# A change to a kernel

A Trainium2 kernel in raw Bass. Each change is traced through the code before it is run; then its result is given, and at the end why.

## The inputs

From the reference program:

~~~python
D_MODEL = 1024
BATCH = 1
SEQ = 2048
DEPTH = 1
D_MIX = D_MODEL
ATTN_WIDTH = D_MIX // 2
SSM_WIDTH = D_MIX - ATTN_WIDTH
QK_NOPE_DIM = 128
QK_ROPE_DIM = 64
V_HEAD_DIM = 128
N_ATTN_HEADS = ATTN_WIDTH // V_HEAD_DIM
Q_RANK = D_MODEL // 4
KV_RANK = D_MODEL // 8
ROPE_THETA = 10000.0
Q_BLOCK = 128
SSM_GROUP_CH = 16
SSM_GROUPS = SSM_WIDTH // SSM_GROUP_CH
SSM_STATE = 64
DT_MIN = 1e-3
DT_MAX = 1e-1
EPS = 1e-6
SPLITS = (Q_RANK, KV_RANK, QK_ROPE_DIM, ATTN_WIDTH, SSM_WIDTH, SSM_WIDTH)
D_IN = sum(SPLITS)
CTX_LEN = 256
GRID_W = 64
HEAD_DIM = 64
ATTN_HEADS = 8
ATTN_KV_HEADS = 2
GQA_GROUP = ATTN_HEADS // ATTN_KV_HEADS
RET_HEADS = 4
RET_QK_DIM = 64
RET_V_DIM = 128
ATTN_WIDTH_2 = ATTN_HEADS * HEAD_DIM
RET_WIDTH = RET_HEADS * RET_V_DIM
MIX_WIDTH = ATTN_WIDTH_2 + RET_WIDTH
PROJ_SIZES = (ATTN_WIDTH_2, ATTN_KV_HEADS * HEAD_DIM, ATTN_KV_HEADS * HEAD_DIM,
              RET_HEADS * RET_QK_DIM, RET_HEADS * RET_QK_DIM, RET_WIDTH, RET_WIDTH)
N_GROUPS = 4
def setup_inputs(seed=0):
    out = dict(first_inputs(seed))
    for name, value in second_inputs(seed + 1).items():
        if name != "x":
            out[name + "_2"] = value
    return out
def setup_inputs(seed=0):
    import zlib
    import numpy as np
    out = dict(_drawn_inputs(seed))
    spreads = {}
    factors = {'s5_lam_re': 64.0,
     'b_glu': 8.0,
     'ctx_2': 4.735,
     'c_ctx_2': 4.066,
     'b_ada_2': 6.044,
     'norm1_g_2': 5.173,
     'attn_q_norm_2': 8.0,
     'attn_k_norm_2': 8.0,
     'ret_gn_g_2': 8.0,
     'ret_gn_b_2': 8.0,
     'norm2_g_2': 4.031,
     'moe_b_grp_2': 8.0,
     'moe_b_exp_2': 27.973}
    for name, (base, spread) in spreads.items():
        noise = np.random.default_rng([zlib.crc32(name.encode()), seed]).standard_normal(out[name].shape)
        drawn = base * np.exp(spread * noise) if base else spread * noise
        out[name] = jnp.asarray(drawn.astype(out[name].dtype))
    for name, factor in factors.items():
        out[name] = (out[name] * factor).astype(out[name].dtype)
    return out
~~~

## The kernel

This version passes the check below. Parts that the changes do not touch are left out, as marked.

~~~python
import math
from contextlib import ExitStack
import numpy as np
import concourse.bass as bass
from concourse import mybir
F32 = mybir.dt.float32
I32 = mybir.dt.int32
F32R = mybir.dt.float32r
ALU = mybir.AluOpType
ACT = mybir.ActivationFunctionType
AX_X = mybir.AxisListType.X
ds = bass.ds
P = 128
BANK = 512
DM = 1024
KC = DM // P
SEQ = 2048
# ... lines 18 to 27 left out
NCH = SEQ // T8
# ... lines 29 to 36 left out
class Tile:
    def __init__(self, i, b, n):
        self.i, self.b, self.n, self.first = i, b, n, isinstance(i, int) and i == 0
    def before(self):
        return Tile(self.i - 1, 1 - self.b, self.n if self.b else self.n - 1)
    def tokens(self):
        return ds(self.i * P, P)
def tile_at(i):
    return Tile(i, i % 2, i // 2)
def tiles(eng, n, body, last=1, up=None):
# ... lines 47 to 70 left out
class Kit:
    def __init__(self, nc, ctx, stage, spent):
        self.nc, self.ctx, self.stage, self.sems = nc, ctx, stage, []
# ... lines 74 to 80 left out
        for sem in self.cleared:
            self.nc.release_semaphore(sem)
        self.spent.extend(self.sems)
    def sb(self, name, shape, dt=F32):
        return self.ctx.enter_context(self.nc.sbuf_tensor(f"{self.stage}_{name}", shape, dt))
    def ps(self, name, shape=(P, BANK), dt=F32):
        return self.ctx.enter_context(self.nc.psum_tensor(f"{self.stage}_{name}", list(shape), dt))
    def sem(self, name):
        self.sems.append(self.nc.alloc_semaphore(f"{self.stage}_{name}"))
        return self.sems[-1]
# ... lines 91 to 109 left out
HG = GB // 2
# ... lines 111 to 113 left out
def project_u(nc, I, D, C, E):
# ... lines 115 to 117 left out
    PIECES = 4
# ... lines 119 to 122 left out
    with ExitStack() as ctx:
# ... lines 124 to 154 left out
        S = {n: k.sem(n) for n in names}
        w_loaded = [k.sem(f"w_loaded{n}") for n in range(PIECES)]
        x_loaded, h_stored, gs_stored = ([k.sem(f"{n}{b}") for b in range(2)] for n in ("x_loaded", "h_stored", "gs_stored"))
        block = ctx.enter_context(nc.Block())
# ... lines 159 to 162 left out
        def _(sp):
            w_view = I["w_in"].rearrange("(k p) n -> p k n", p=P)
            def load_x(t):
                if t >= 2:
                    sp.wait_ge(S["hT_ps"], 2 * (t - 1))
                sp.dma_start(X[t % 2][:], I["x"][t * P:(t + 1) * P, :]).then_inc(x_loaded[t % 2], 16)
            def load_w(n):
                at = ZC + AW + n * PC
                sp.dma_start(RAW[:, n], w_view[:, :, at:at + PC]).then_inc(w_loaded[n], 16)
# ... lines 172 to 276 left out
        def _(act):
            def square_sum(t):
                b = t % 2
                act.wait_ge(x_loaded[b], 16 * (t // 2 + 1))
# ... lines 281 to 298 left out
            def weights_high(n):
                act.wait_ge(w_loaded[n], 16)
# ... lines 301 to 371 left out
        def _(dve):
# ... lines 373 to 381 left out
            def weights_high():
                dve.wait_ge(w_loaded[0], 16)
# ... lines 384 to 410 left out
            def rope_angles():
# ... lines 412 to 419 left out
                dve.sem_inc(S["rope_reduced"], 1)
            def power_angles():
# ... lines 422 to 434 left out
                dve.sem_inc(S["powers_reduced"], 1)
                do(dve.tensor_scalar(turns[:], RN[:, :, T8], 1 / (2 * math.pi), None, ALU.mult))
            def powers():
# ... lines 438 to 441 left out
                dve.sem_inc(S["powers_spent"], 1)
# ... lines 443 to 457 left out
            def angles(m):
# ... lines 459 to 465 left out
                dve.sem_inc(S["angles_ready"], 1)
# ... lines 467 to 517 left out
def project_z(nc, I, D, C, E):
    with ExitStack() as ctx:
# ... lines 520 to 554 left out
        S = {n: k.sem(n) for n in names}
        hh_loaded, hl_loaded, ga_stored, stored = ([k.sem(f"{n}{b}") for b in range(2)] for n in ("hh_loaded", "hl_loaded", "ga_stored", "stored"))
        ga_loaded = [S["ga_loaded0"], S["ga_loaded1"]]
        block = ctx.enter_context(nc.Block())
# ... lines 559 to 648 left out
        def _(pe):
# ... lines 650 to 664 left out
            def gate(i):
# ... lines 666 to 813 left out
        def _(dve):
# ... lines 815 to 832 left out
            def combine(n, r, dst, done):
                dve.wait_ge(S["rope_a"], n)
                dve.tensor_tensor(dst[:, :, 0:half], dst[:, :, 0:half], r[:, :, 0:half], ALU.subtract)
                return dve.tensor_tensor(dst[:, :, half:RD], dst[:, :, half:RD], r[:, :, half:RD], ALU.add).then_inc(S[done], 1)
# ... lines 837 to 919 left out
def attention(nc, I, C, D, M, stage, copied, heads, dv, key_tiles, scale, nope, key_sets, sets_of_head, value_parts, parts_of_head, load_query,
              query_dmas, values, out):
    with ExitStack() as ctx:
# ... lines 923 to 926 left out
        KH, KL = ([M["keys_1"][m] if n == 1 else k.sb(f"{name}{n}", [P, nk], F32R) for n in range(len(key_sets))] for m, name in enumerate(("KH", "KL")))
# ... lines 928 to 940 left out
        PIECES = 2 * KC
# ... lines 942 to 961 left out
        S = {n: k.sem(n) for n in names}
# ... lines 963 to 965 left out
        stored = [k.sem(f"stored{b}") for b in range(2)]
        row_loaded = [k.sem(f"row_loaded{b}") for b in range(2)]
        block = ctx.enter_context(nc.Block())
        def unit(t, h):
            return t.i * heads + h
        def before(t, h):
            return (t, h - 1) if h else (t.before(), heads - 1)
# ... lines 973 to 979 left out
        def lower(eng, n, keys):
            raw = KL[n][:, keys].bitcast(F32)
            return eng.tensor_tensor(KL[n][:, keys], raw, KH[n][:, keys].bitcast(F32), ALU.subtract)
        @block.sync
        def _(sp):
            wait = waiting_sp(sp, S["sp_turn"])
            for b in range(2):
                sp.sem_inc(stored[b], 16)
            sp.sem_inc(S["row_added"], 1)
            sp.sem_inc(S["row_stored"], 16)
# ... lines 990 to 1006 left out
            def load_row(t):
                columns = ds(t.i * ROW + 2 * DM, ROW)
                sp.dma_start(row_w[t.b][:], I["w_ada"].rearrange("(k p) n -> p k n", p=P)[:, :, columns]).then_inc(row_loaded[t.b], 16)
                sp.dma_start(row_x[t.b][:].rearrange("p a n -> p (a n)"), I["row_terms"][:, ds(t.i * (3 * ROW), 3 * ROW)]).then_inc(row_loaded[t.b], 16)
            def store_row(t):
                wait(S["row_ready"], t.i + 1)
                sp.dma_start(D["gates"][:, ds(t.i * ROW, ROW)], row_out[:]).then_inc(S["row_stored"], 16)
            def load_split(t):
                if not t.first:
                    wait(S["split2_stored"], 32 * t.i)
                sp.dma_start(raw2[:], I["w_out_2"].rearrange("(k p) n -> p k n", p=P)[:, :, ds(t.i * SPLIT, SPLIT)]).then_inc(S["raw2_loaded"], 16)
            def store_split(t):
                wait(S["low2_ready"], t.i + 1)
                for part, dst in ((high2[:].bitcast(F32), D["w2h"]), (raw2[:], D["w2l"])):
                    sp.dma_start(dst.rearrange("(k p) n -> p k n", p=P)[:, :, ds(t.i * SPLIT, SPLIT)], part).then_inc(S["split2_stored"], 16)
            def tile(t):
                load_row(t)
                if not (isinstance(t.i, int) and t.i >= NT - 2):
                    wait(S["q_split"], t.i + 2)
# ... lines 1026 to 1030 left out
                if not (isinstance(t.i, int) and t.i == NT - 1):
                    wait(S["ada_multiplied"], t.i + 1)
# ... lines 1033 to 1038 left out
            def store(t):
                wait(S["o_ready"], (t.i + 1) * heads)
                sp.dma_start(out[t.tokens(), :], OB[t.b][:]).then_inc(stored[t.b], 16)
            def load_scan():
                wait(S["p_ready"], ((NT - 1) * heads + 1) * banks)
# ... lines 1044 to 1229 left out
        def _(dve):
# ... lines 1231 to 1272 left out
            def modulation(t):
                dve.wait_ge(S["ada_ps"], t.i + 1)
                dve.tensor_copy(mod[:, ds(t.i, 1), :], pC[:, 0:2].unsqueeze(1)).then_inc(S["ada_moved"], 1)
# ... lines 1276 to 1291 left out
            def tile(t):
                for h in range(heads):
# ... lines 1294 to 1305 left out
                    if any_before:
                        for g in range(4, banks):
                            move(*before(t, h), g)
                        finish(*before(t, h), (h - 1) % 2)
                if not t.first:
                    row(t.before())
# ... lines 1312 to 1355 left out
def s5(nc, I, D, C, M):
    HD2 = 2 * HG
    with ExitStack() as ctx:
        k = Kit(nc, ctx, "s5", C["spent"])
        d_col = k.sb("d_col", [P, NG])
        RING = 3
# ... lines 1362 to 1369 left out
        Y = [k.sb(f"Y{b}", [P, HG, NCH]) for b in range(2)]
# ... lines 1371 to 1374 left out
        S = {n: k.sem(n) for n in names}
        x_loaded, t_loaded = ([M[early]] + [k.sem(f"{n}{b}") for b in range(1, RING)] for n, early in (("x_loaded", "inputs_loaded"), ("t_loaded", "tables_loaded")))
        c_loaded = [k.sem(f"c_loaded{b}") for b in range(RING)]
        L_dma, y_stored = ([k.sem(f"{n}{b}") for b in range(2)] for n in ("L_dma", "y_stored"))
        block = ctx.enter_context(nc.Block())
# ... lines 1380 to 1404 left out
        def load_turn(eng, h):
# ... lines 1406 to 1408 left out
            load_inputs(eng, D, X[b], h, x_loaded[b])
# ... lines 1410 to 1414 left out
        def store_outputs(eng, h, times):
            for t in times:
                eng.dma_start(y_view[t, :, h * HG:(h + 1) * HG, :], Y[h % 2][t * GC:(t + 1) * GC, :, :]).then_inc(y_stored[h % 2], 16)
        @block.sync
        def _(sp):
# ... lines 1420 to 1430 left out
            def store(h):
                sp.wait_ge(S["y_moved"], 2 * (h + 1))
                store_outputs(sp, h, range(T8 // 2 if h == TURNS - 1 else T8))
# ... lines 1434 to 1447 left out
            for h in range(TURNS):
                if h + 1 < TURNS:
                    bands(h + 1)
                store(h)
# ... lines 1452 to 1456 left out
        def _(pe):
# ... lines 1458 to 1477 left out
            def states(h, j):
                b, r, n = h % 2, h % RING, HD2 * h + j
                if j == 0:
                    pe.wait_ge(S["w_moved"], USES * h + 4)
                    pe.wait_ge(x_loaded[r], 16 * T8 * (h // RING + 1))
# ... lines 1483 to 1531 left out
        def _(act):
# ... lines 1533 to 1546 left out
            def move_outputs(h):
                if h >= 2:
                    act.wait_ge(y_stored[h % 2], 16 * T8 * (h // 2))
                for j in range(2):
                    n = 2 * h + j
                    act.wait_ge(S["y_ps"], n + 1)
                    act.activation(Y[h % 2][:, 2 * j:2 * j + 2, :].rearrange("p a b -> p (a b)"), pY[n % 2][:], ACT.Copy).then_inc(S["y_moved"], 1)
# ... lines 1554 to 1597 left out
def waiting_sp(sp, turn):
    def wait(sem, value):
        sp.wait_ge(sem, value)
        sp.sem_inc(turn, 1)
    return wait
def mix_1(nc, I, D, C, M):
    with ExitStack() as ctx:
# ... lines 1605 to 1630 left out
        S = {n: k.sem(n) for n in names}
        loaded, x_loaded, stored, y_loaded = ([k.sem(f"{n}{b}") for b in range(2)] for n in ("loaded", "x_loaded", "stored", "y_loaded"))
        block = ctx.enter_context(nc.Block())
# ... lines 1634 to 1653 left out
        def _(sp):
            wait = waiting_sp(sp, S["turn"])
            for b in range(2):
                sp.sem_inc(stored[b], 16)
            def load(t):
                tok, b = t.tokens(), t.b
                sp.dma_start(AO[b][:], D["ao"][tok, :]).then_inc(loaded[b], 16)
                sp.dma_start(GA[b][:], D["ga"][tok, :]).then_inc(loaded[b], 16)
                sp.dma_start(GS[b][:], D["gs"].rearrange("(m p) t -> p m t", p=P)[:, :, tok]).then_inc(loaded[b], 16)
            def load_x(t):
                sp.dma_start(XT[t.b][:], I["x"][t.tokens(), :]).then_inc(x_loaded[t.b], 16)
            load_states(sp, 0, range(SM // 2))
            load(tile_at(0))
# ... lines 1667 to 1672 left out
            load(tile_at(1))
# ... lines 1674 to 1676 left out
            def store(t):
                wait(S["x1_ready"], t.i + 1)
                sp.dma_start(D["x1"][t.tokens(), :], X1[t.b][:]).then_inc(stored[t.b], 16)
            def tile(t):
                if not t.first:
                    store(t.before())
                    if not (isinstance(t.i, int) and t.i == NT - 1):
                        nxt = Tile(t.i + 1, 1 - t.b, t.n + t.b)
                        load_x(nxt)
                if not (isinstance(t.i, int) and t.i >= NT - 2):
                    wait(S["cs_ready"], t.i + 1)
                    wait(S["av_ready"], t.i + 1)
                    load(Tile(t.i + 2, t.b, t.n + 1))
# ... lines 1690 to 1697 left out
            store(tile_at(NT - 1))
# ... lines 1699 to 1701 left out
        def _(dve):
# ... lines 1703 to 1714 left out
            def add_x(t):
                dve.wait_ge(S["tmp_ready"], t.i + 1)
                dve.wait_ge(x_loaded[t.b], 16 * t.n + 16)
                dve.tensor_tensor(X1[t.b][:], X1[t.b][:], XT[t.b][:], ALU.add).then_inc(S["x1_ready"], 1)
            def gelu_inner(t):
                i = t.i
                for m in range(SM):
                    src = YS[:, m, :, ds(i * (P // T8), P // T8)].rearrange("p t c -> p c t")
# ... lines 1723 to 1736 left out
            def tile(t):
# ... lines 1738 to 1743 left out
                if more:
                    gelu_inner(Tile(i + 1, 1 - b, t.n + b))
# ... lines 1746 to 1754 left out
                if more:
                    gelu(Tile(i + 1, 1 - b, t.n + b))
# ... lines 1757 to 1763 left out
                else:
                    last_stage(t.before())
# ... lines 1766 to 1775 left out
                if not t.first:
                    add_x(t.before())
# ... lines 1778 to 1794 left out
        def _(act):
# ... lines 1796 to 1803 left out
            def tile(t):
# ... lines 1805 to 1817 left out
                if not (isinstance(i, int) and i == NT - 1):
                    gelu_tanh(Tile(i + 1, 1 - b, t.n + b))
# ... lines 1820 to 1825 left out
                else:
                    last_stage_sqrt(t.before())
# ... lines 1828 to 1851 left out
        def _(pe):
# ... lines 1853 to 1877 left out
            def tile(t):
# ... lines 1879 to 1886 left out
                if not t.first:
                    last_stage(t.before())
# ... lines 1889 to 1906 left out
EARLY = 1
def project_2(nc, I, D, C, M):
    with ExitStack() as ctx:
# ... lines 1910 to 1933 left out
        S = {n: k.sem(n) for n in names}
        x_loaded = [M["x_first_loaded"], k.sem("x_loaded1")]
        w_loaded = M["w_in_2_loaded"] + [k.sem(f"w_loaded{n}") for n in range(EARLY, len(BANKS2))]
# ... lines 1937 to 1941 left out
        block = ctx.enter_context(nc.Block())
# ... lines 1943 to 1950 left out
        def after(t):
            return Tile(t.i + 1, 1 - t.b, t.n + t.b)
# ... lines 1953 to 1970 left out
        def _(sp):
            wait = waiting_sp(sp, S["turn"])
            sp.sem_inc(S["v_stored"], 16 * V_STORES)
            sp.sem_inc(S["t_stored"], 16 * T_STORES)
            def load_x(i, b, ctx_tile=False):
                src = I["ctx"][(i - NT) * P:(i - NT + 1) * P, :] if ctx_tile else D["x1"][ds(i * P, P), :]
                sp.dma_start(X[b][:], src).then_inc(x_loaded[b], 16)
# ... lines 1978 to 1981 left out
            for n in range(EARLY, len(BANKS2)):
                lo, hi = BANKS2[n]
                sp.dma_start(low_part(n).bitcast(F32), w_view[:, :, lo:hi]).then_inc(w_loaded[n], 16)
            def store(t):
                tok = t.tokens()
                if not is_ctx(t):
                    wait(S["g_moved"], t.i + 1)
                wait(S["v_moved"], t.i + 1)
                wait(S["zk_moved"], t.i + 1)
                sp.dma_start(D["va"][tok, :], VA[:]).then_inc(S["v_stored"], 16)
                sp.dma_start(D["vr"].rearrange("(h p) x -> p h x", p=P)[:, :, ds(t.i * RV, RV)], VR[:].rearrange("p (h d) -> p h d", d=RV)).then_inc(S["v_stored"], 16)
                if not is_ctx(t):
                    sp.dma_start(D["gr"].rearrange("(h p) x -> p h x", p=P)[:, :, ds(t.i * RV, RV)], GR[:].rearrange("p (h d) -> p h d", d=RV)).then_inc(S["v_stored"], 16)
                wait(S["kr_moved"], t.i + 1)
                sp.dma_start(D["krt"].rearrange("(h p) x -> p h x", p=P)[:, :, ds(t.i * HD, HD)], KR[:].rearrange("p (h d) -> p h d", d=HD)).then_inc(S["t_stored"], 16)
                wait(S["tr_moved"], turns_before(t.i + 1) + 1)
                if is_ctx(t):
                    sp.dma_start(D["qka"][QA:QA + KA, tok], TA[:, 4, :]).then_inc(S["t_stored"], 16)
                    return
                sp.dma_start(D["qka"].rearrange("(c p) t -> p c t", p=P)[:, :, tok], TA[:]).then_inc(S["t_stored"], 16)
                qk = D["qkr"].rearrange("(c p) t -> p c t", p=P)
                sp.dma_start(qk[:, 0:2, tok], TR[:, 0:2, :]).then_inc(S["t_stored"], 16)
                sp.dma_start(qk[:, 2:4, tok], TR[:, 2:4, :]).then_inc(S["t_stored"], 16)
            def tile(t):
                if not (isinstance(t.i, int) and t.i >= NTT - 2):
                    wait(S["hT_ps"], 2 * t.i + 2)
                    load_x(t.i + 2, t.b, isinstance(t.i, int) and t.i + 2 >= NT)
                if not t.first:
                    store(t.before())
# ... lines 2011 to 2013 left out
            store(tile_at(NTT - 1))
# ... lines 2015 to 2017 left out
        def _(pe):
# ... lines 2019 to 2038 left out
            def tile(t):
                i, b = t.i, t.b
                pe.wait_ge(S["hT_ready"], i + 1)
                for n, (lo, hi) in banks_of(t).items():
# ... lines 2043 to 2057 left out
                    if n == 3 and not is_last(t):
                        transposed(after(t))
                    if n == 2 and not t.first:
                        turned(t.before())
# ... lines 2062 to 2065 left out
        def _(act):
            def square_sum(t):
                i, b = t.i, t.b
                act.wait_ge(x_loaded[b], 16 * t.n + 16)
# ... lines 2070 to 2085 left out
            def tile(t):
                i, b = t.i, t.b
                if not is_last(t):
                    square_sum(after(t))
                if not t.first:
                    heads(t.before())
                    moves(t.before())
# ... lines 2093 to 2095 left out
                if not is_last(t):
                    modulate(after(t))
# ... lines 2098 to 2114 left out
            act.sem_inc(S["tr_moved"], 1)
            def weights_high(n):
                lo, hi = BANKS2[n]
                act.wait_ge(w_loaded[n], 16)
# ... lines 2119 to 2129 left out
        def _(dve):
# ... lines 2131 to 2141 left out
            def tile(t):
# ... lines 2143 to 2145 left out
                if not t.first:
                    norm_rope(t.before())
                    if not is_ctx(t.before()):
                        gate(t.before())
                if not is_last(t):
                    normalise(after(t))
# ... lines 2152 to 2163 left out
                if not is_last(t):
                    low(after(t))
            def gate(t):
# ... lines 2167 to 2169 left out
            def norm_rope(t):
# ... lines 2171 to 2194 left out
                else:
                    shape = [P, all_h, half]
                    c = bcast(cos[:, ds(i, 1), :], shape)
                    s = bcast(sin[:, ds(i, 1), :], shape)
# ... lines 2199 to 2220 left out
def attention_2(nc, I, C, D, M):
# ... lines 2222 to 2227 left out
    RING, LAG = 6, 4
# ... lines 2229 to 2233 left out
    R = M["ret"]
    with ExitStack() as ctx:
# ... lines 2236 to 2238 left out
        KL = [k.sb(f"KL{g}", [P, NK], F32R) for g in range(HKV)]
# ... lines 2240 to 2245 left out
        PH, PL = (k.sb(n, [P, RING, QW], F32R) for n in ("PH", "PL"))
# ... lines 2247 to 2260 left out
        S = {n: k.sem(n) for n in names}
        k_loaded = [k.sem(f"k_loaded{g}") for g in range(HKV)]
        q_loaded = [k.sem(f"q_loaded{b}") for b in range(2)]
        stored = [k.sem(f"stored{b}") for b in range(2)]
        block = ctx.enter_context(nc.Block())
        @block.sync
        def _(sp):
# ... lines 2268 to 2284 left out
            for n in range(SURE, NB + 1):
                sp.dma_start(D["yb"][n * P:(n + 1) * P, :], zeros[:]).then_inc(S["yb_zeroed"], 16)
# ... lines 2287 to 2294 left out
            sp.wait_ge(S["yb_zeroed"], 16 * (NB + 1 - SURE))
# ... lines 2296 to 2526 left out
def retention(nc, I, D, C, M):
    with ExitStack() as ctx:
# ... lines 2529 to 2532 left out
        R = M["ret"]
# ... lines 2534 to 2550 left out
        S = {n: k.sem(n) for n in names}
        kv_loaded, q_loaded, g_loaded, stored = ([k.sem(f"{n}{b}") for b in range(2)] for n in ("kv_loaded", "q_loaded", "g_loaded", "stored"))
        block = ctx.enter_context(nc.Block())
# ... lines 2554 to 2575 left out
        def _(sp):
# ... lines 2577 to 2591 left out
            def store(h):
                sp.wait_ge(S["out_ready"], h + 1)
                sp.dma_start(D["ret"][h * P:(h + 1) * P, :], O[h % 2][:].rearrange("p n d -> p (n d)")).then_inc(stored[h % 2], 16)
# ... lines 2595 to 2605 left out
            for h in range(HR):
                if h + 1 < HR:
                    load_k(h + 1)
                if h >= 1:
                    store(h - 1)
# ... lines 2611 to 2818 left out
NE = NGRP * EPG
DE = 512
NL = NGRP + NE
NB = 2 * SEQ // P + NE - 1
NBT = NB + 3
# ... lines 2824 to 2827 left out
def mix_2(nc, I, D, C, M):
    with ExitStack() as ctx:
        k = Kit(nc, ctx, "m2", C["spent"])
        w_r, b_r, gate = k.sb("w_r", [P, KC, NL]), k.sb("b_r", [P, NL]), k.sb("gate", [P, DM])
# ... lines 2832 to 2848 left out
        S = {n: k.sem(n) for n in names}
        loaded, a_loaded, x_loaded, stored = ([k.sem(f"{n}{b}") for b in range(2)] for n in ("loaded", "a_loaded", "x_loaded", "stored"))
        block = ctx.enter_context(nc.Block())
        def is_last(t):
            return isinstance(t.i, int) and t.i == NT - 1
        def after(t):
            return Tile(t.i + 1, 1 - t.b, t.n + t.b)
# ... lines 2856 to 2859 left out
        def _(sp):
            wait = waiting_sp(sp, S["turn"])
            for b in range(2):
                sp.sem_inc(stored[b], 32)
            def load(t):
                b = t.b
                sp.dma_start(RT[b][:].rearrange("p (h d) -> p h d", d=RV), D["ret"].rearrange("(h p) x -> p h x", p=P)[:, :, ds(t.i * RV, RV)]).then_inc(loaded[b], 16)
# ... lines 2867 to 2869 left out
            def load_x(t):
                sp.dma_start(X1[t.b][:], D["x1"][t.tokens(), :]).then_inc(x_loaded[t.b], 16)
            load(tile_at(0))
            load_attention(tile_at(0))
            load(tile_at(1))
            load_attention(tile_at(1))
            load_x(tile_at(0))
            for row, dst in enumerate((gate, shift, scale)):
# ... lines 2878 to 2883 left out
            def store(t):
                wait(S["xh_ready"], t.i + 1)
                sp.dma_start(D["x2"][t.tokens(), :], X2[t.b][:]).then_inc(stored[t.b], 16)
                sp.dma_start(D["h"][t.tokens(), :], XH[t.b][:]).then_inc(stored[t.b], 16)
            def tile(t):
                if not (isinstance(t.i, int) and t.i >= NT - 2):
                    wait(S["ct_ps"], t.i + 1)
                    load(Tile(t.i + 2, t.b, t.n + 1))
                if not t.first:
                    store(t.before())
                    if not (isinstance(t.i, int) and t.i == NT - 1):
                        load_x(Tile(t.i + 1, 1 - t.b, t.n + t.b))
                if not (isinstance(t.i, int) and t.i >= NT - 2):
                    wait(S["a_split"], t.i + 1)
                    load_attention(Tile(t.i + 2, t.b, t.n + 1))
            tiles(sp, NT, tile, last=3)
            store(tile_at(NT - 1))
# ... lines 2901 to 2903 left out
        def _(pe):
# ... lines 2905 to 2929 left out
            def tile(t):
# ... lines 2931 to 2937 left out
                for h in range(2):
# ... lines 2939 to 2943 left out
                    if h == 0:
                        if i >= 2:
                            logits(t.before().before())
                        if not is_last(t):
                            branches_transposed(after(t))
                mm.then_inc(S["m_ps"], 1)
                if not t.first:
                    transposed(t.before())
# ... lines 2952 to 2958 left out
        def _(act):
# ... lines 2960 to 2973 left out
            def tile(t):
                i, b = t.i, t.b
                if not is_last(t):
                    branches_moved(after(t))
                if not t.first:
                    modulate(t.before())
# ... lines 2980 to 2990 left out
        def _(dve):
# ... lines 2992 to 3001 left out
            def tile(t):
                i, b = t.i, t.b
                if not is_last(t):
                    branches_split(after(t))
                if i >= 2:
                    logits(t.before().before())
                dve.wait_ge(S["m_ps"], i + 1)
                dve.wait_ge(stored[b], 32 * t.n + 32)
                dve.tensor_tensor(X2[b][:], pM[b][:].rearrange("p a b -> p (a b)"), gate[:], ALU.mult).then_inc(S["gated"], 1)
                dve.wait_ge(S["gated"], i + 1)
                dve.wait_ge(x_loaded[b], 16 * t.n + 16)
# ... lines 3013 to 3022 left out
            def logits(t):
                dve.wait_ge(S["l_ps"], t.i + 1)
                dve.tensor_tensor(M["logits"][:, ds(t.i, 1), :], pL[:, 0:NL].unsqueeze(1), b_r[:].unsqueeze(1), ALU.add).then_inc(S["l_moved"], 1)
# ... lines 3026 to 3029 left out
def gather(pool, D, M, i):
    pool.indirect_dma_start(out=M["XG"][i % 2][:], out_offset=None, in_=D["h"],
                            in_offset=bass.IndirectOffsetOnAxis(ap=M["slots"][:, i:i + 1], axis=0),
                            bounds_check=SEQ - 1, oob_is_err=False).then_inc(M["rows_gathered"][i % 2], 16)
def dispatch(nc, I, D, C, M):
    with ExitStack() as ctx:
# ... lines 3036 to 3048 left out
        cnt, nblk, last, start = (k.sb(n, [P, NE]) for n in "cnt nblk last start".split())
# ... lines 3050 to 3054 left out
        in_block = k.sb("in_block", [P, 2 * NT, NB + 1], F32R)
# ... lines 3056 to 3059 left out
        S = {n: k.sem(n) for n in names}
        block = ctx.enter_context(nc.Block())
# ... lines 3062 to 3071 left out
        def _(sp):
# ... lines 3073 to 3075 left out
            for n in ("gate", "up"):
                src = I["moe_w_" + n].rearrange("e (p k) n -> p e (k n)", p=P)
                sp.dma_start(M["W"][n][0][:].unsqueeze(1), src[:, ds(first, 1), :]).then_inc(M["first_loaded"][n], 16)
# ... lines 3079 to 3088 left out
        def _(pe):
# ... lines 3090 to 3097 left out
            for q in range(4):
                pe.wait_ge(S["rows_in"], q + 1)
                for j in range(8 * q, 8 * q + 8):
                    mm = pe.matmul(ps[:, 0:NB + 1], in_row[:, j, :], in_block[:, j, :], start=j == 0, stop=j == 2 * NT - 1)
            mm.then_inc(S["listed"], 1)
        @block.vector
        def _(dve):
# ... lines 3105 to 3171 left out
            shape = [P, 2 * NT, NB + 1]
            tt(in_block[:], bcast(flat(of_block).unsqueeze(2), shape), bcast(blocks_c[:, 0:NB + 1].unsqueeze(1), shape), ALU.is_equal)
            for n in range(2):
                d = dve.tensor_tensor(in_block[:, n * NT:(n + 1) * NT, :], in_block[:, n * NT:(n + 1) * NT, :],
                                      bcast(token[:].unsqueeze(2), [P, NT, NB + 1]), ALU.mult)
# ... lines 3177 to 3187 left out
            do(dve.tensor_copy(M["pairs_in_use"][:], pairs[:]))
            do(dve.memset(M["slots"][:, NB + 1:NBT], SEQ))
            dve.wait_ge(S["listed"], 1)
            dve.tensor_scalar(M["slots"][:, 0:NB + 1], ps[:, 0:NB + 1], float(SEQ), None, ALU.add).then_inc(S["slots_ready"], 1)
# ... lines 3192 to 3198 stand in the diff
        kinds = ("gate", "up", "down")
        W = M["W"]
        WH = {n: k.sb(f"{n}_high", [P, KC * DE], F32R) for n in kinds}
# ... lines 3202 to 3206 left out
        Y = [k.sb(f"Y{b}", [P, DM]) for b in range(2)]
        pT = k.ps("pT", (P, 2, BANK))
        pG, pU, pH = k.ps("pG"), k.ps("pU"), k.ps("pH")
        pD = k.ps("pD", (P, 2, BANK))
        names = "turn t_ps xt_high xt_low g_ps u_ps th_ready silu_ready hh_ready ht_ps ht_high ht_low d_ps y_ready".split()
        S = {n: k.sem(n) for n in names}
# ... lines 3213 to 3219 stand in the diff
                "down": I["moe_w_down"].rearrange("e (p k) n -> p e (k n)", p=P)}
        def after(t):
            return Tile(t.i + 1, 1 - t.b, t.n + t.b)
        def raw(n, t):
            return W[n][t.b if n == "up" else 0]
        def raw_loaded(n, t):
            return (w_loaded["up"][t.b], 16 * t.n + 16) if n == "up" else (w_loaded[n][0], 16 * t.i + 16)
        @block.sync
        def _(sp):
            wait = waiting_sp(sp, S["turn"])
            for b in range(2):
                sp.sem_inc(stored[b], 16)
            def load(n, t, free=None):
                e = sp.value_load(M["block_expert"][0:1, ds(t.i, 1)], min_val=0, max_val=NE - 1)
                changed = M["block_new2" if n == "up" else "block_new"]
                new = None if isinstance(t.i, int) and t.i < len(W[n]) else sp.value_load(changed[0:1, ds(t.i, 1)], min_val=0, max_val=1)
                if free is not None:
                    wait(w_low[n], free)
                sp.dma_start(raw(n, t)[:].unsqueeze(1), view[n][:, ds(e, 1), :], cond=new).then_inc(raw_loaded(n, t)[0], 16)
            def store(t):
                wait(S["y_ready"], t.i + 2)
                sp.dma_start(D["yb"][ds(t.i * P, P), :], Y[t.b][:]).then_inc(stored[t.b], 16)
            for n in ("gate", "up"):
                sp.wait_ge(M["first_loaded"][n], 16)
                sp.sem_inc(w_loaded[n][0], 16)
            load("gate", tile_at(1), 1)
            def tile(t):
                i = t.i
                load("down", t, None if t.first else i)
                load("up", after(t), None if t.first else i)
                if not t.first:
                    store(t.before())
                load("gate", Tile(i + 2, t.b, t.n + 1), i + 2)
            def skipped(j):
                wait(S["t_ps"], 2 * j + 3)
                sp.sem_inc(S["t_ps"], 2)
            pairs = tiles_in_use(sp, *in_use, tile, skipped)
            last = last_in_use(pairs)
            wait(w_loaded["gate"][0], 16 * last.i + 48)
            wait(w_low["gate"], last.i + 2)
            load_residual(sp, D, M, 0)
            wait(w_loaded["up"][0], 16 * pairs + 32)
            wait(w_loaded["up"][1], 16 * pairs + 16)
            wait(w_low["up"], last.i + 1)
            load_residual(sp, D, M, 1)
            load_residual(sp, D, M, 2)
            wait(w_loaded["down"][0], 16 * last.i + 16)
# ... lines 3267 to 3281 stand in the diff
                pe.wait_ge(x_loaded[t.b], 16 * t.n + 16)
                for c in range(KC):
                    tr = pe.transpose(pT[:, c // 4, (c % 4) * P:(c % 4 + 1) * P], XG[t.b][:, c * P:(c + 1) * P], C["ident"][:])
# ... lines 3285 to 3294 left out
            def down(t):
# ... lines 3296 to 3298 left out
                pe.wait_ge(S["y_ready"], i + 1)
# ... lines 3300 to 3310 left out
            def tile(t):
                i = t.i
                pe.wait_ge(S["xt_high"], i + 1)
                pe.wait_ge(w_high["gate"], i + 1)
                if not t.first:
                    pe.wait_ge(S["silu_ready"], i)
                gate_up(t, pG, "gate", XH, WH, first=True)
                if not t.first:
                    hidden_transposed(t.before())
                pe.wait_ge(S["xt_low"], i + 1)
                transposed(after(t))
                gate_up(t, pG, "gate", XL, WH)
                pe.wait_ge(w_low["gate"], i + 1)
                gate_up(t, pG, "gate", XH, WL, last=True).then_inc(S["g_ps"], 1)
                if not t.first:
                    down(t.before())
# ... lines 3327 to 3331 left out
            pe.sem_inc(S["d_ps"], 1)
# ... lines 3333 to 3337 left out
        def _(act):
            def high(n, t):
                act.wait_ge(*raw_loaded(n, t))
                act.activation(WH[n][:], raw(n, t)[:], ACT.Copy).then_inc(w_high[n], 1)
# ... lines 3342 to 3345 left out
                act.wait_ge(S["ht_ps"], t.i + 1)
                act.wait_ge(S["d_ps"], t.i + 1)
                act.activation(HTH[:].rearrange("p a b -> p (a b)"), pH[:], ACT.Copy).then_inc(S["ht_high"], 1)
            def results(t):
                act.wait_ge(stored[t.b], 16 * t.n + 16)
                act.wait_ge(S["d_ps"], t.i + 2)
                act.activation(Y[t.b][:], pD[:].rearrange("p a b -> p (a b)"), ACT.Copy).then_inc(S["y_ready"], 1)
            def tile(t):
                i = t.i
                if not t.first:
                    act.wait_ge(S["u_ps"], i)
                high("up", t)
                if not t.first:
                    move_hidden(t.before())
# ... lines 3360 to 3363 left out
                high("gate", after(t))
                move(after(t))
                if not t.first:
                    results(t.before())
                high("down", t)
            act.sem_inc(S["y_ready"], 1)
            high("gate", tile_at(0))
            move(tile_at(0))
            last = last_in_use(tiles_in_use(act, *in_use, tile))
            move_hidden(last)
            results(last)
            act.wait_ge(S["y_ready"], last.i + 2)
            act.dma_start(D["yb"][ds(last.i * P, P), :], Y[last.b][:]).then_inc(stored[last.b], 16)
        @block.vector
        def _(dve):
            by_chunk = lambda x: x[:].rearrange("p (q c) -> p c q", c=KD)
            def low(n, t):
                dve.wait_ge(w_high[n], t.i + 1)
                dve.tensor_tensor(WL[n][:], raw(n, t)[:], WH[n][:].bitcast(F32), ALU.subtract).then_inc(w_low[n], 1)
            def move(t):
# ... lines 3384 to 3390 left out
            def tile(t):
                i = t.i
                if not t.first:
                    move_hidden(t.before())
# ... lines 3395 to 3397 left out
                low("gate", after(t))
                move(after(t))
                dve.wait_ge(S["silu_ready"], i + 1)
                dve.wait_ge(S["u_ps"], i + 1)
                dve.scalar_tensor_tensor(HH[:], HH[:], 0.5, by_chunk(pU), ALU.mult, ALU.mult).then_inc(S["hh_ready"], 1)
                low("down", t)
            low("gate", tile_at(0))
# ... lines 3405 to 3411 stand in the diff
        gate, final_g = k.sb("gate", [P, DM]), k.sb("final_g", [P, DM])
        Y1, Y2 = ([k.sb(f"{n}{b}", [P, DM]) for b in range(DEEP)] for n in ("Y1", "Y2"))
        X2 = [space[:, c * DM:(c + 1) * DM] for space in M["X2"] for c in range(4)]
        junk = k.sb("junk", [P, DM])
        diagonal = [k.sb(f"diagonal{n}", [P, NT, P]) for n in range(2)]
        pS = [k.ps(f"pS{n}", (P, 2, BANK)) for n in range(3)]
        ssq, std, rstd = (k.sb(n, [P, NT]) for n in ("ssq", "std", "rstd"))
# ... lines 3419 to 3425 stand in the diff
                sp.wait_ge(S["out_ready"], i + 1)
                sp.dma_start(out[i * P:(i + 1) * P, :], Y1[i % DEEP][:]).then_inc(stored[i % DEEP], 16)
            sp.dma_start(gate[:], D["gates"][:, 3 * DM:4 * DM]).then_inc(S["loaded_c"], 16)
            sp.dma_start(final_g[:], I["final_g"]).then_inc(S["loaded_c"], 16)
            sp.wait_ge(S["sum_ready"], 1)
            load_residual(sp, D, M, 3)
            for i in range(NT):
                store(i)
            for b in range(DEEP):
# ... lines 3435 to 3440 stand in the diff
                    pool.wait_ge(S["sum_ready"], i - DEEP + 1)
                pool.indirect_dma_start(out=Y2[b][:], out_offset=None, in_=D["yb"],
                                        in_offset=bass.IndirectOffsetOnAxis(ap=M["dest"][:, 1, i:i + 1], axis=0)).then_inc(y2_loaded[b], 16)
                if i >= DEEP:
# ... lines 3445 to 3450 stand in the diff
                act.wait_ge(S["x3_ready"], i + 1)
                act.activation(junk[:], X2[i], ACT.Square, accum_out=ssq[:, i:i + 1]).then_inc(S["ssq_done"], 1)
                act.wait_ge(S["ssq_done"], i + 1)
                act.activation(std[:, i:i + 1], ssq[:, i:i + 1], ACT.Sqrt, bias=C["eps"][:], scale=1 / DM).then_inc(S["std_ready"], 1)
# ... lines 3455 to 3477 left out
        def _(dve):
# ... lines 3479 to 3485 left out
            for i in range(NT):
                b = i % DEEP
                dve.wait_ge(S["sum_ready"], i + 1)
                dve.tensor_tensor(Y1[b][:], pS[i % len(pS)][:].rearrange("p a b -> p (a b)"), gate[:], ALU.mult).then_inc(S["gated"], 1)
# ... lines 3490 to 3495 left out
def block_pair_kernel(nc, I, out):
    D = {}
    for name, rows, cols in (
# ... lines 3499 to 3502 left out
        ("h", SEQ, DM), ("yb", (NB + 1) * P, DM), ("tv", NT * P, GB * POWERS * GC), ("tu", NT * P, GB * POWERS * GC),
        ("w_in_2", DM, PROJ), ("w_out", DM, DM), ("w2h", DM, DM), ("w2l", DM, DM), ("hh", DM, DM * 2), ("hl", DM, DM * 2), ("cos", NT * P, HG * NCH), ("sin", NT * P, HG * NCH),
    ):
        D[name] = nc.dram_tensor("between_" + name, [rows, cols], F32, kind="Internal").ap()
    with ExitStack() as ctx:
        spent = []
        k = Kit(nc, ctx, "all", spent)
        C = {"spent": spent, "ident": k.sb("ident", [P, P]), "ones": k.sb("ones", [P, P]), "eps": k.sb("eps", [P, 1]),
             "one": k.sb("one", [P, 1]), "half_pi": k.sb("half_pi", [P, 1]), "mag8": k.sb("mag8", [P, NDG]), "half_sign": k.sb("half_sign", [P, 1])}
        M = {"mod": k.sb("mod", [P, 2 * KC, 2]), "cs": k.sb("cs", [P, KC, 2])}
# ... lines 3513 to 3564 left out
        with ExitStack() as weights:
            raw = Kit(nc, weights, "w", spent)
            M["W"] = {n: [raw.sb(f"{n}{b}", [P, KC * DE]) for b in range(2 if n == "up" else 1)] for n in ("gate", "up", "down")}
            M["X2"] = [M["W"]["gate"][0], *M["W"]["up"], M["W"]["down"][0]]
            M["XG"] = [raw.sb(f"XG{b}", [P, DM]) for b in range(2)]
            M["rows_gathered"] = [raw.sem(f"rows_gathered{b}") for b in range(2)]
# ... lines 3571 to 3578 stand in the diff
                k.clear_spent(pool)
                pool.sem_clear(C["loaded"])
                pool.sem_clear(M["constants_loaded"])
# ... lines 3582 to 3588 left out
    I = {n: c(inp[n][0]) for n in ("x", "w_in", "w_uq", "w_ukv", "w_glu", "w_out")}
# ... lines 3590 to 3626 left out
        I[n] = c(inp[n + "_2"][0])
# ... lines 3628 to 3652 left out
    I = {n: nc.dram_tensor("in_" + n, a.shape, mybir.dt.from_np(a.dtype), kind="ExternalInput").ap() for n, a in arrays.items()}
# ... lines 3654 to 3657 left out
~~~

## The check

Each version is built for the chip and then run in the instruction-level simulator with its race detector on. The run must end, and the outputs must be finite and agree with the reference within bounds. A version can fail by a data race, a semaphore race, a deadlock, NaN or inf, wrong values, a read of memory that it has not written, or a refusal by the build. The simulator fills memory that was never written with NaN and refuses most reads of bytes that still belong to an earlier tile.

## Change 1, to the kernel above

~~~diff
--- before.py
+++ after.py
@@ -3192,7 +3192,7 @@
 def load_residual(sp, D, M, n):
     rows = D["x2"].rearrange("(n p) d -> p n d", p=P)
     sp.dma_start(M["X2"][n][:].rearrange("p (n d) -> p n d", d=DM), rows[:, 4 * n:4 * n + 4, :]).then_inc(M["x2_loaded"][n], 16)
-def experts(nc, I, D, C, M):
+def experts(nc, I, D, C, M, block):
     with ExitStack() as ctx:
         k = Kit(nc, ctx, "e", C["spent"])
         KD = DE // P
@@ -3213,7 +3213,6 @@
         w_high, w_low = ({n: k.sem(f"{what}_{n}") for n in kinds} for what in ("w_high", "w_low"))
         w_loaded = {n: [k.sem(f"w_loaded_{n}{b}") for b in range(len(W[n]))] for n in kinds}
         x_loaded, stored = M["rows_gathered"], [k.sem(f"stored{b}") for b in range(2)]
-        block = ctx.enter_context(nc.Block())
         in_use = ((SURE - 1) // 2, NB // 2, M["pairs_in_use"][0:1, 0:1])
         view = {"gate": I["moe_w_gate"].rearrange("e (p k) n -> p e (k n)", p=P),
                 "up": I["moe_w_up"].rearrange("e (p k) n -> p e (k n)", p=P),
@@ -3267,15 +3266,13 @@
             wait(w_low["down"], last.i + 1)
             for b in range(2):
                 wait(stored[b], 16 * pairs + 32)
+            sp.sem_inc(M["experts_left"], 1)
         @block.gpsimd
         def _(pool):
             k.clear_spent(pool)
             for i in range(2, NB + 2):
                 pool.wait_ge(S["t_ps"], i - 1)
-                pool.wait_ge(x_loaded[i % 2], 16 * (i // 2))
                 gather(pool, D, M, i)
-            pool.wait_ge(x_loaded[0], 16 * (NB // 2 + 2))
-            pool.wait_ge(x_loaded[1], 16 * (NB // 2 + 1))
         @block.tensor
         def _(pe):
             def transposed(t):
@@ -3405,7 +3402,7 @@
             move(tile_at(0))
             last = last_in_use(tiles_in_use(dve, *in_use, tile))
             move_hidden(last)
-def combine(nc, I, D, C, M, out):
+def combine(nc, I, D, C, M, out, block):
     with ExitStack() as ctx:
         k = Kit(nc, ctx, "c", C["spent"])
         DEEP = 8
@@ -3419,7 +3416,6 @@
         names = "loaded_c diagonal_ready sum_ready gated x3_ready ssq_done std_ready rstd_ready out_ready".split()
         S = {n: k.sem(n) for n in names}
         y1_loaded, y2_loaded, stored = ([k.sem(f"{n}{b}") for b in range(DEEP)] for n in ("y1_loaded", "y2_loaded", "stored"))
-        block = ctx.enter_context(nc.Block())
         @block.sync
         def _(sp):
             def store(i):
@@ -3435,6 +3431,7 @@
                 sp.wait_ge(stored[b], 16 * (NT // DEEP))
         @block.gpsimd
         def _(pool):
+            pool.wait_ge(M["experts_left"], 1)
             for i in range(NT):
                 b = i % DEEP
                 if i >= DEEP:
@@ -3445,6 +3442,8 @@
                     pool.wait_ge(stored[b], 16 * (i // DEEP))
                 pool.indirect_dma_start(out=Y1[b][:], out_offset=None, in_=D["yb"],
                                         in_offset=bass.IndirectOffsetOnAxis(ap=M["dest"][:, 0, i:i + 1], axis=0)).then_inc(y1_loaded[b], 16)
+            pool.wait_ge(M["rows_gathered"][0], 16 * (NB // 2 + 2))
+            pool.wait_ge(M["rows_gathered"][1], 16 * (NB // 2 + 1))
         @block.scalar
         def _(act):
             def norm(i):
@@ -3571,8 +3570,10 @@
             M["first_loaded"] = {n: raw.sem(f"first_loaded_{n}") for n in ("gate", "up")}
             M["x2_loaded"] = [raw.sem(f"x2_loaded{n}") for n in range(len(M["X2"]))]
             dispatch(nc, I, D, C, M)
-            experts(nc, I, D, C, M)
-            combine(nc, I, D, C, M, out)
+            M["experts_left"] = raw.sem("experts_left")
+            with nc.Block() as block:
+                experts(nc, I, D, C, M, block)
+                combine(nc, I, D, C, M, out, block)
         with nc.Block() as block:
             @block.gpsimd
             def _(pool):
~~~

### Trace

1. The hunks in order.
 - `experts` takes `block`.
 - Its own `nc.Block()` is removed.
 - SP ends `experts` with `sp.sem_inc(M["experts_left"], 1)`. The pool loop loses its per-gather wait on `x_loaded[i % 2]` and the two final waits.
 - `combine` takes `block`.
 - Its own `nc.Block()` is removed.
 - Its pool body opens with `pool.wait_ge(M["experts_left"], 1)`.
 - The two final `rows_gathered` waits now end that pool body.
 - The caller allocates `experts_left` and opens one Block for both stages.

2. What the removed Block boundary carried. Each engine now goes from its last `experts` instruction to its first `combine` instruction with only semaphores between. The `ExitStack` of `experts` still closes before `combine` allocates, so the SBUF and PSUM of `combine` lie over the bytes of `experts`. Every engine therefore needs its own order against the tail of `experts`. The Trainium architecture page states that engines run in parallel and synchronize only through semaphores.

3. Tail of `experts` by engine.
 - SP: `wait(stored[b], 16 * pairs + 32)` fits an initial 16 plus `pairs + 1` stores per buffer, so the last tile is `2*pairs + 1`. SP has also waited for `w_low` of gate, up and down.
 - ACT: the last action is the DMA of `Y[last.b]`, after `results(last)`, which waits for `d_ps`.
 - PE: the last work is `down(last)`.
 - DVE: the last action is `move_hidden(last)`, the producer of the low hidden part that `down(last)` consumes. DVE leaves before PE has finished `down(last)`.

4. SP in `combine`. It loads `gate` and `final_g`, the first 8 KiB of the reused region, over `WH["gate"]`. Are readers of `WH["gate"]` finished? PE's gate products of the last tile precede `down(last)`, which precedes the stored result; DVE's `low("gate", after(last))` is covered by `wait(w_low["gate"], last.i + 2)`. Those loads are ordered.

5. Pool in `combine`. The gathers into `Y1` and `Y2` cover bytes of `WH` and whatever follows it. `experts_left` reaches 1 after all waits of SP, so PE, ACT and DVE work of `experts` is behind it, and so are both stores to `yb`. The new wait closes the pool side. PE's sums need those gathers, so `pS` over `pT`, `pG`, `pU`, `pH` and `pD` is ordered as well.

6. ACT in `combine`. The printed `norm(i)` starts with `act.wait_ge(S["x3_ready"], i + 1)`, downstream of the sums. Its `junk` and `ssq` writes are late enough.

7. DVE in `combine`. The printed loop waits for `sum_ready`. The semaphore `diagonal_ready` and the buffers `diagonal` have a producer earlier, in left-out lines. SP, pool and the printed part of ACT do not write them, so the writer is in left-out lines, of ACT or of DVE, which the diff does not touch. Where do they lie? `gate` and `final_g` take 8 KiB, `Y1` 8 * 4 = 32, `Y2` 32, `junk` 4: offset 76 KiB. Each diagonal is 16 * 128 * 4 = 8 KiB, so the pair spans 76 to 92 KiB.

8. What `experts` keeps there. `WH` is 3 * 16 = 48 KiB. The next declarations are left out; `WL`, if it follows in the same order, puts `WL["down"]` at 80 to 96 KiB. `down(last)` on PE can still be reading the low down weights after `move_hidden(last)`. A DVE that writes the diagonals straight after `move_hidden(last)` then writes bytes PE is still reading. No printed line makes DVE wait for the last `d_ps` or for `experts_left`. A wait on `loaded_c` ahead of the diagonals would close this, since SP loads late; those lines are left out.

9. Gathers in `experts`. `gather(i)` writes `XG[i % 2]`, now guarded only by `pool.wait_ge(S["t_ps"], i - 1)`. First trips: i = 2 needs one transpose, that of tile 0, which itself waited for its gather. That is safe, and a middle trip is the same: `transposed(i-2)` follows `x_loaded`.

10. The skipped range. `skipped(j)` does `wait(S["t_ps"], 2 * j + 3)` and `sp.sem_inc(S["t_ps"], 2)`. With j = `pairs`, the real transposes end at `t_ps` = `2*pairs + 3`. `gather(2*pairs + 3)` needs `2*pairs + 2`, a real transpose. `gather(2*pairs + 5)`, same buffer, needs `2*pairs + 4`, met by SP's increment alone. The removed wait `pool.wait_ge(x_loaded[i % 2], 16 * (i // 2))` was the line that held it until the earlier gather had landed. The Trainium skill's DMA page says two DMAs through the same engine are not ordered and the completion semaphore is the only order an author has. So two gathers into one `XG` are unordered whenever `pairs < NB // 2`.

11. Does that overlap write bytes? The slots of unused blocks are `SEQ`, past `bounds_check=SEQ - 1`, and `oob_is_err=False`, so real bytes may not move. Whether the detector counts the named destination is not settled by the printed lines. It is a second, weaker candidate.

12. Counts and clears. The moved waits: b = 0 has gathers 0, 2, ... through the last even one, `NB // 2 + 2`; b = 1 has `NB // 2 + 1`, with `NB` odd. Both are met, so no hang. Semaphores released when `experts` closes were cleared by the pool ahead of its gathers; those gathers lead through PE's transposes to every other engine's tail, so reuse in `combine` is ordered. `XG` belongs to the outer `weights` stack and is not reused by `combine`.

13. Weighing. The new wait protects the pool only; SP is protected by its own waits, PE and ACT by data. DVE is the engine without a printed guard, and the diagonals probably cover weights that PE reads in `down(last)`. The unordered same-buffer gathers add to that. Both are unordered accesses to the same memory. The rest holds, so the forecast is a data race, with a pass possible if the left-out DVE lines wait first.

Verdict before the run: it fails with a data race (chance of passing: 33 in 100).

### Result

The version failed with a data race.

~~~text
RaceCondition: Single-core race (core 0)
WRITE(w_XG1) without proper synchronization with prior op WRITE(w_XG1) that updates w_rows_gathered1 to 384, but this WRITE only waited on w_rows_gathered1 >= 368 since its last clear or decrement (400 increments before that are not counted). Both are SDMA packets (numbered per (queue, engine) ring, over the whole run, in the order their producers registered them): prior is packets on SWDGE queue 0 (qPoolDynamic) engines 0,1,2,3,4,5,6,7,8,9,10,11,12,13,14,15 (#47 on engine 0); current is packets on SWDGE queue 0 (qPoolDynamic) engines 0,1,2,3,4,5,6,7,8,9,10,11,12,13,14,15 (#49 on engine 0): sa [cut]
Prior Instruction I-28415 :  PL DMACopy out=[dt.float32@w_XG1_set:[[1024, 128], [1, 1024]]] in=[dt.float32@between_h_set:[[1024, 2048], [1, 1024]], dt.int32@all_slots_set+47:[[66, 128], [1, 1]], R[Pool_val_2047_28413]] queue=qPoolDynamic mode=Copy oob_is_err=False cce_op=AluOpType.bypass single_packet=False ant_dge_precooked=False  update:S[w_rows_gathered1]+=16
Current Instruction I-28423 :  PL DMACopy out=[dt.float32@w_XG1_set:[[1024, 128], [1, 1024]]] in=[dt.float32@between_h_set:[[1024, 2048], [1, 1024]], dt.int32@all_slots_set+49:[[66, 128], [1, 1]], R[Pool_val_2047_28421]] queue=qPoolDynamic mode=Copy oob_is_err=False cce_op=AluOpType.bypass single_packet=False ant_dge_precooked=False  update:S[w_rows_gathered1]+=16
~~~

## Trying a fix

Step 10 found this fault: both writes of `w_XG1` are gathers, 47 and 49 by their `all_slots_set` offsets, and the second had waited only for 368 where the first ends at 384. The message is cut after "sa". The removed `pool.wait_ge(x_loaded[i % 2], 16 * (i // 2))` asked for exactly 384.

~~~diff
--- before.py
+++ after.py
@@ -3273,4 +3273,5 @@
             for i in range(2, NB + 2):
                 pool.wait_ge(S["t_ps"], i - 1)
+                pool.wait_ge(x_loaded[i % 2], 16 * (i // 2))
                 gather(pool, D, M, i)
         @block.tensor
@@ -3403,4 +3404,5 @@
             last = last_in_use(tiles_in_use(dve, *in_use, tile))
             move_hidden(last)
+            dve.wait_ge(M["experts_left"], 1)
 def combine(nc, I, D, C, M, out, block):
     with ExitStack() as ctx:
~~~

Each gather again follows the landing of the previous one in its buffer, while the shared Block and the two late final waits stay. The added DVE wait closes the likely overlap of step 8. It cannot deadlock: everything SP awaits before `experts_left` needs only DVE work ahead of that wait. The remaining risk is an early write over reused bytes, or a semaphore used early, in left-out lines of `combine`, which the first fault may have hidden. A pass is likelier than not. Chance of passing: 84 in 100.

The patched version passed the check.

The run confirms the restored gather wait together with the DVE wait; the patched version was not run on a chip. The restored wait cures the reported pair. The DVE wait rests on step 8's guess at left-out lines; no run tested it alone, so its need is not proven. It is likely more order than needed. The shared Block and the late final waits stay.

## Why change 1 failed

The rule that decides the case rests on the Trainium skill's DMA page: a DMA's write is ordered after an earlier DMA's write by a wait on the earlier one's completion semaphore, not by sharing one engine and queue. Within one ring a later packet's write does come after an earlier packet's read, but that does not order two writes. `S["t_ps"]` counts transposes and, through `skipped`, also increments behind which no transpose stands. Before the change, the per-gather wait on `x_loaded[i % 2]` held each gather until its buffer's previous one had landed.

On a chip no harm follows from this pair (not run). No printed line reads `XG[1]` after tile 45, unused blocks likely carry slot `SEQ` beyond `bounds_check=SEQ - 1`, and the final `rows_gathered` waits still hold. Only the checker objects.

The trace in hindsight. The forecast of a data race was right. Its leading cause was not the one reported: steps 7, 8 and 13 put the DVE diagonals first, on left-out lines and a guessed layout, while the reported pair is the one that step 10 derived, with `pairs` = 22.

Step 10 is false in "whenever `pairs < NB // 2`": the loop ends at gather `NB + 1`, so `2*pairs + 5` exists only up to `pairs` = `NB // 2 - 2`. With the slot stride of 66, `NB` is 63 and the bound is 29, not 30.

Step 11's doubt is settled as far as the slots of gathers 47 and 49 are `SEQ`, which the printed lines make likely: the detector counts the named destination. The patched version also orders DVE.

To carry over. When a wait on a DMA's completion is dropped because a consumer's semaphore seems to imply it, check every increment of that semaphore, including those made for skipped tiles where no consumer ran.
